# A change to a kernel

A Trainium2 kernel in Tile for eight cores. Each change is traced through the code before it is run; then its result is given, and at the end why.

## The inputs

From the reference program:

~~~python
D_MODEL = 1024
BATCH = 1
SEQ = 128
DEPTH = 2
DEC_BATCH = 1
DEC_SEQ = 256
PAST_LEN = 128
GRID_W = 64
N_EVEN = (DEPTH + 1) // 2
N_ODD = DEPTH // 2
D_CONV = D_MODEL // 2
CONV_W = 3
MLA_HEADS = 8
NOPE_DIM = 64
ROPE_DIM = 32
V_DIM = (D_MODEL // 2) // MLA_HEADS
QK_DIM = NOPE_DIM + ROPE_DIM
Q_RANK = 3 * D_MODEL // 8
KV_RANK = D_MODEL // 4
AX_FREQS = ROPE_DIM // 4
ROPE_BASE = 10000.0
Q_BLOCK = 128
EV_SPLITS = [D_CONV, 2 * D_CONV, 3 * D_CONV, 3 * D_CONV + Q_RANK, 3 * D_CONV + Q_RANK + KV_RANK]
EV_IN = 3 * D_CONV + Q_RANK + KV_RANK + ROPE_DIM
EV_MIX = D_CONV + MLA_HEADS * V_DIM
CHUNK = 128
D_GM = D_MODEL
GM_GROUPS = 8
GM_CH = D_GM // GM_GROUPS
N_EXPERTS = 16
N_GROUPS = 4
EXP_PER_GROUP = N_EXPERTS // N_GROUPS
TOP_K = 2
D_EXPERT = D_MODEL // 4
EPS = 1e-6
kernel_name = "hybrid_flow_prefix_conv_mla_gmlp_moe"
_drawn_inputs = setup_float32
def setup_float32(seed: int = 0) -> dict:
    key = jax.random.key(0)
    ks = iter(jax.random.split(key, 40))
    nrm = lambda shape, sc: jax.random.normal(next(ks), shape, jnp.float32) * sc
    D = D_MODEL
    return {
        "x_prompt": nrm((BATCH, SEQ, D), 1.0),
        "x_sample": nrm((DEC_BATCH, DEC_SEQ, D), 1.0),
        "cache_ckv": nrm((DEC_BATCH, N_EVEN, PAST_LEN, KV_RANK), 1.0),
        "cache_krope": nrm((DEC_BATCH, N_EVEN, PAST_LEN, ROPE_DIM), 1.0),
        "c": nrm((DEC_BATCH, D), 1.0),
        "c_ctx": nrm((D,), 1.0),
        "w_ada": nrm((DEPTH, D, 6 * D), 0.5 * D ** -0.5),
        "b_ada": nrm((DEPTH, 6 * D), 0.02),
        "g_mix": 1.0 + nrm((DEPTH, D), 0.02),
        "g_ffn": 1.0 + nrm((DEPTH, D), 0.02),
        "g_final": 1.0 + nrm((D,), 0.02),
        "ev_w_in": nrm((N_EVEN, D, EV_IN), D ** -0.5),
        "conv_w": nrm((N_EVEN, CONV_W, D_CONV), CONV_W ** -0.5),
        "q_norm_g": 1.0 + nrm((N_EVEN, Q_RANK), 0.02),
        "w_q_up": nrm((N_EVEN, Q_RANK, MLA_HEADS * QK_DIM), Q_RANK ** -0.5),
        "kv_norm_g": 1.0 + nrm((N_EVEN, KV_RANK), 0.02),
        "w_kv_up": nrm((N_EVEN, KV_RANK, MLA_HEADS * (NOPE_DIM + V_DIM)), KV_RANK ** -0.5),
        "ev_w_out": nrm((N_EVEN, EV_MIX, D), EV_MIX ** -0.5),
        "gm_w_in": nrm((N_ODD, D, 2 * D_GM), D ** -0.5),
        "gm_v_g": 1.0 + nrm((N_ODD, D_GM), 0.02),
        "gm_w_s": nrm((N_ODD, GM_GROUPS, CHUNK, CHUNK), CHUNK ** -0.5),
        "gm_b_s": 1.0 + nrm((N_ODD, GM_GROUPS, CHUNK), 0.02),
        "gm_w_out": nrm((N_ODD, D_GM, D), D_GM ** -0.5),
        "router_w": nrm((D, N_EXPERTS), D ** -0.5),
        "router_b": nrm((N_EXPERTS,), 0.01),
        "moe_w1": nrm((DEPTH, N_EXPERTS, D, D_EXPERT), D ** -0.5),
        "moe_w3": nrm((DEPTH, N_EXPERTS, D, D_EXPERT), D ** -0.5),
        "moe_w2": nrm((DEPTH, N_EXPERTS, D_EXPERT, D), D_EXPERT ** -0.5),
    }
def setup_float32(seed=0):
    import zlib
    import numpy as np
    out = dict(_drawn_inputs(seed))
    spreads = {}
    factors = {'cache_krope': 3.249,
     'g_final': 2.916,
     'q_norm_g': 8.0,
     'kv_norm_g': 3.053,
     'gm_v_g': 2.997,
     'gm_b_s': 3.735}
    for name, (base, spread) in spreads.items():
        noise = np.random.default_rng([zlib.crc32(name.encode()), seed]).standard_normal(out[name].shape)
        drawn = base * np.exp(spread * noise) if base else spread * noise
        out[name] = __import__('jax').numpy.asarray(drawn.astype(out[name].dtype))
    for name, factor in factors.items():
        out[name] = (out[name] * factor).astype(out[name].dtype)
    return out
def setup_inputs():
    return {k: jnp.asarray(v).astype(jnp.bfloat16) for k, v in setup_float32(0).items()}
~~~

## The kernel

This version passes the check below. Parts that the changes do not touch are left out, as marked.

~~~python
import numpy as np
from concourse import mybir
import concourse.bass as bass
BF = mybir.dt.bfloat16
F32 = mybir.dt.float32
HF = mybir.dt.float16
AF = mybir.ActivationFunctionType
OP = mybir.AluOpType
X = mybir.AxisListType.X
EPS = 1e-6
SC = 96.0 ** -0.5
C8 = ("core_a", "core_b", "hbm")
def input_shard_spec():
    return {
        "c": (None, C8),
        "c_ctx": (C8,),
        "w_ada": (None, C8, None),
        "conv_w": (None, None, C8),
        "w_kv_up": (None, None, C8),
        "gm_v_g": (None, C8),
        "gm_w_s": (None, C8, None, None),
        "gm_b_s": (None, C8, None),
# ... lines 23 to 41 left out
def kernel(tc, ins, outs):
    nc = tc.nc
    V, S, P, G, SP = nc.vector, nc.scalar, nc.tensor, nc.gpsimd, nc.sync
# ... lines 45 to 47 left out
    for a in range(4):
        for i in range(4):
            for j in range(4):
                tri[:, a * 16 + i * 4 + j] = 1.0 if j < i else 0.0
    tri_dram = nc.inline_tensor(tri, name="tri_table")
    eye_np = np.zeros((128, 192), np.float32)
# ... lines 54 to 69 left out
    def dep(inst, on):
        if on is not None:
            tc.add_manual_dep(
                inst.ins, on.ins.name,
                mybir.DependencyInfo(mybir.DependencyClass.Sync, mybir.DependencyReason.DATA),
                reason="order bulk load")
        return inst
    def after(inst, on):
        if on is not None:
            tc.add_manual_dep(
                inst.ins, on.ins.name,
                mybir.DependencyInfo(mybir.DependencyClass.NoSync, mybir.DependencyReason.DATA),
                reason="issue order")
        return inst
    def tables(name, on=None):
        return after(S.preload_act_table_set(name), on)
    with tc.sbuf_pool(name="sb", bufs=1) as sb, tc.sbuf_pool(name="wk", bufs=2) as wk, \
            tc.psum_pool(name="pa", bufs=4) as pa, tc.psum_pool(name="pb", bufs=2) as pb, \
            tc.psum_pool(name="pc", bufs=1) as pcp, \
            tc.manual_schedule(engines={
                mybir.EngineType.SP, mybir.EngineType.Pool, mybir.EngineType.PE,
                mybir.EngineType.DVE, mybir.EngineType.Activation}):
        def T(shape, dt, name, tag=None):
            return sb.tile(shape, dt, name=name, tag=tag or name)
        def PA(dt=F32, shape=(128, 384)):
            return pa.tile(list(shape), dt, tag="pa", name="pat")
        def PB(dt=F32, shape=(128, 384)):
            return pb.tile(list(shape), dt, tag="pb", name="pbt")
        cv = T([128, 2], BF, "cv")
        S.dma_start(out=cv[:, 1:2], in_=ins["c"][0].unsqueeze(1))
        G.dma_start(out=cv[:, 0:1], in_=ins["c_ctx"][:].unsqueeze(1))
        tables("natural_log_exp_and_others")
        eye = T([128, 192], F32, "eye")
        wada = [T([128, 6144], BF, "wada0", "wA"), None]
        for a, b in ((0, 768), (768, 2048)):
            SP.dma_start(out=wada[0][:, a:b], in_=ins["w_ada"][0, :, a:b])
        SP.dma_start(out=eye[:], in_=eye_dram[:])
        xo = T([48, 1024], BF, "xo")
        gid = G.partition_id()
        G.dma_start(out=xo[16:48, :], in_=ins["x_sample"][0, bass.ds(gid * 32, 32), :])
        G.dma_start(out=xo[0:16, :], in_=ins["x_prompt"][0, bass.ds(gid * 16, 16), :])
        ckc = T([128, 256], BF, "ckc")
        G.dma_start(out=ckc[:], in_=ins["cache_ckv"][0, 0])
        krc = T([128, 64], BF, "krc")
        G.dma_start(out=krc[:, 0:32], in_=ins["cache_krope"][0, 0])
        vrs = {}
        vrow = {}
        def vload(q, nm, ap, n):
            vrs[nm] = T([n, 128], BF, "vr_" + nm)
            q.dma_start(out=vrs[nm][:], in_=ap)
        br = T([96, 128], BF, "br")
        SP.dma_start(out=br[:], in_=ins["b_ada"].rearrange("l (k p) -> (l k) p", p=128))
        vload(SP, "g_mix", ins["g_mix"].rearrange("l (k p) -> (l k) p", p=128), 16)
        wi = T([128, 8, 672], BF, "wi", "wB")
        def load_win(lo, n, hs_, on=None):
            for h in hs_:
                dep(SP.dma_start(out=wi[:, 4 * h:4 * h + 4, lo:lo + n],
                             in_=ins["ev_w_in"][0, 512 * h:512 * h + 512, 1536 + lo:1536 + lo + n].rearrange("(k p) m -> p k m", p=128)), on if h == hs_[0] else None)
        load_win(384, 288, (0,))
        pid = SP.partition_id()
        load_win(384, 288, (1,))
        ropeo = T([128, 48], F32, "ropeo")
        def rsqrt(out, ssq, n):
            S.activation(out=out, in_=ssq, func=AF.Ln, scale=1.0 / n, bias=epst[0:out.shape[0], :])
            return S.activation(out=out, in_=out, func=AF.Exp, scale=-0.5)
        pay = [32, 64, 96]
        ada_s = [T([128, n], F32, "ada_s%d" % i) for i, n in enumerate(pay)]
        ada_r = [T([128, 8, n], F32, "ada_r%d" % i) for i, n in enumerate(pay)]
        md = [T([128, 48, 2], F32, "md%d" % l) for l in range(2)]
        kvs = T([128, 6, 48], HF, "kvs")
        kvr = T([128, 8, 6, 48], HF, "kvr")
        qs = T([128, 8, 48], F32, "qs")
        qr = T([128, 8, 48], F32, "qr")
        mix = [T([128, 8, 48], HF, "mix%d" % l, "mix") for l in range(2)]
        mixr = [T([128, 8, 48], HF, "mixr%d" % l) for l in range(2)]
        hs = [[T([128, 4, 48], HF, "hs%d%d" % (i, h)) for h in range(2)] for i in range(4)]
        hall = [[T([128, 8, 4, 48], HF, "hall%d%d" % (i, h)) for h in range(2)] for i in range(4)]
        cs = [T([16, 48], HF, "cs%d" % l) for l in range(2)]
        crv = [T([16, 8, 48], HF, "crv%d" % l) for l in range(2)]
        ys = [[None] * 4 for l in range(2)]
        yr = [[T([128, 8, 2, 48], HF, "yr%d%d" % (l, i)) for i in range(4)] for l in range(2)]
        sq_s = T([128, 3], F32, "sq_s")
# ... lines 152 to 155 left out
        with tc.collective(replica_groups=groups, shared_outs=[t[:] for t in shared], sems=28) as cc:
# ... lines 157 to 168 left out
            def send(out, in_, **kw):
                s = sems.pop(0)
                n = cc.remote_dma_broadcast_einops(out, in_, remote_sem=s, **kw)
                cc.wait_inc(s, n, acquire=[out])
                return cc.last_trigger
            def send_h(i):
                return [send(hall[i][h][:], hs[i][h][:], repeat="R p k c -> S p R k c") for h in range(2)]
            def flat(t):
                return t[:].rearrange("p k c -> p (k c)")
            def r8(ps):
                return ps.rearrange("p (r c) -> p r c", r=8)
            def split(hi, lo, src):
                a = S.copy(out=hi, in_=src)
                return a, V.tensor_tensor(out=lo, in0=src, in1=hi, op=OP.subtract)
            SEG = ((1, slice(16, 48), 32), (0, slice(0, 16), 16))
            zs = T([128, 384], BF, "zs")
            V.memset(zs[:], 0.0)
            def busy(n):
                ps = PB()
                for _ in range(n):
                    P.matmul(ps[:], lhsT=zs[:, 0:128], rhs=zs[:], start=True, stop=True)
            ce = T([128, 2], F32, "ce")
            S.activation(out=ce[:], in_=cv[:], func=AF.Exp, scale=-1.0)
            V.tensor_scalar(out=ce[:], in0=ce[:], scalar1=1.0, scalar2=None, op0=OP.add)
            V.reciprocal(out=ce[:], in_=ce[:])
            c32 = T([128, 2], F32, "c32")
            V.tensor_tensor(out=c32[:], in0=ce[:], in1=cv[:], op=OP.mult)
            cT = T([128, 2, 2], HF, "cT")
            V.tensor_copy(out=cT[:, 0, :], in_=c32[:])
            V.tensor_tensor(out=cT[:, 1, :], in0=c32[:], in1=cT[:, 0, :], op=OP.subtract)
            ident = T([128, 128], BF, "ident")
            V.tensor_copy(out=ident[:], in_=eye[:, 0:128])
            V.tensor_copy(out=idh[:], in_=eye[:, 0:128])
            def ada(i, l, b0, nb):
                pm = PB()
                for m in range(nb):
                    P.matmul(pm[:, 4 * m:4 * m + 4], lhsT=wada[l][:, (b0 + m) * 128:(b0 + m + 1) * 128],
                             rhs=cT[:].rearrange("p a b -> p (a b)"), start=True, stop=True)
                ada.red = V.tensor_reduce(out=ada_s[i][:].rearrange("p (m v) -> p m v", v=2),
                                          in_=pm[:, 0:4 * nb].rearrange("p (m h v) -> p m v h", h=2, v=2), axis=X, op=OP.add)
                return send(ada_r[i][:], ada_s[i][:], repeat="R p f -> S p R f")
            def ada_sum(i, l, b0, nb):
                m = md[l][:, b0:b0 + nb, :]
                V.tensor_reduce(out=m.rearrange("p m v -> p (m v)"), in_=ada_r[i][:].rearrange("p r f -> p f r"), axis=X, op=OP.add)
                V.tensor_tensor(out=m, in0=m, in1=bt[:, l * 48 + b0:l * 48 + b0 + nb].unsqueeze(2).broadcast_to([128, nb, 2]), op=OP.add)
            tr_a0 = ada(0, 0, 0, 16)
            xown = [T([128, 4, 48], F32, "xown%d" % h, "xA%d" % h) for h in range(2)]
            pxo = []
            for h in range(2):
                ps = PA()
                for k in range(4):
                    P.matmul(ps[:, k * 48:(k + 1) * 48], lhsT=xo[:, (4 * h + k) * 128:(4 * h + k + 1) * 128], rhs=ident[0:48, 0:48],
                             start=True, stop=True)
                pxo.append(ps)
            wkv = T([128, 2, 128], BF, "wkv")
            G.dma_start(out=wkv[:], in_=ins["w_kv_up"][0].rearrange("(k p) m -> p k m", p=128))
            vload(G, "kvg", ins["kv_norm_g"].rearrange("l (k p) -> (l k) p", p=128), 2)
            vload(G, "qg", ins["q_norm_g"].rearrange("l (k p) -> (l k) p", p=128), 3)
            cw = T([3, 64], BF, "cw")
            G.dma_start(out=cw[:], in_=ins["conv_w"][0])
            kr3 = krc[:].rearrange("p (o a h f) -> p o a h f", o=2, a=2, h=2)
            G.tensor_copy(out=kr3[:, 1, :, 0, :], in_=kr3[:, 0, :, 1, :])
            G.tensor_scalar(out=kr3[:, 1, :, 1, :], in0=kr3[:, 0, :, 0, :], scalar1=-1.0, scalar2=None, op0=OP.mult)
            def rstd_begin():
                return pcp.tile([128, 48], F32, tag="pc0", name="pss_")
            def sq_act(x, n):
                sq = wk.tile([128, 4, 48], HF, name="sqo")
                S.activation(out=sq[:, 0:n], in_=x, func=AF.Square)
                return sq
            def sq_mm(ps, sq, n0, n, total=8, tok=False):
                for k in range(n):
                    if tok:
                        P.matmul(ps[0:48, 0:1], lhsT=sq[:, k, :], rhs=ones[:, 0:1], start=(n0 + k == 0), stop=(n0 + k == total - 1))
                        continue
                    P.matmul(ps[:], lhsT=ones[:], rhs=sq[:, k, :], start=(n0 + k == 0), stop=(n0 + k == total - 1))
            def rstd_end(ps, n=1024):
                r = wk.tile([128, 48], F32, name="rso")
                rsqrt(r[:], ps[:], n)
                return r
            def tokbc(r, n=8):
                return r[:].unsqueeze(1).broadcast_to([128, n, 48])
            def k4c(ps, n=4):
                return ps.rearrange("p (k c) -> p k c", k=n)
            sqx = [sq_act(k4c(pxo[0][:, 0:192]), 4)]
            xb = wk.tile([128, 4, 48], HF, name="sqo")
            V.tensor_copy(out=flat(xb), in_=pxo[1][:, 0:192])
            V.tensor_tensor(out=xb[:], in0=xb[:], in1=xb[:], op=OP.mult)
            sqx.append(xb)
            psx = rstd_begin()
            for h in range(2):
                sq_mm(psx, sqx[h], 4 * h, 4)
            rx = rstd_end(psx)
            dep(SP.dma_start(out=ropeo[:], in_=rope_dram[bass.ds(pid, 1)].rearrange("o p c -> (o p) c")), ada.red)
            load_win(0, 384, (0, 1))
            wqr = T([128, 3, 768], BF, "wqr", "hid")
            for k in range(3):
                SP.dma_start(out=wqr[:, k], in_=ins["w_q_up"][0, k * 128:(k + 1) * 128, :])
            vt = T([128, 48], F32, "vt")
            bt = T([128, 96], F32, "bt")
            cwt = T([64, 3], F32, "cwt")
            def vmake(nms):
                c0 = vmake.n
                ps = PB()
                for nm in nms:
                    n = vrs[nm].shape[0]
                    vrow[nm] = (vmake.n, vmake.n + n)
                    P.matmul(ps[:, vmake.n:vmake.n + n], lhsT=vrs[nm][:], rhs=ident[0:n, 0:n], start=True, stop=True)
                    vmake.n += n
                V.tensor_copy(out=vt[:, c0:vmake.n], in_=ps[:, c0:vmake.n])
            vmake.n = 0
            def vec(nm, l=0, n=8):
                a, _ = vrow[nm]
                return vt[:, a + l * n:a + (l + 1) * n]
            pvr = PB()
            P.matmul(pvr[:, 128:224], lhsT=br[:], rhs=ident[0:96, 0:96], start=True, stop=True)
            V.tensor_copy(out=bt[:], in_=pvr[:, 128:224])
            vmake(["g_mix"])
            busy(9)
            def gains(l, kind, g, name):
                A = T([128, 8, 2], F32, name)
                V.scalar_tensor_tensor(out=A[:], in0=md[l][:, kind * 8:kind * 8 + 8, :], scalar=1.0,
                                       in1=vec(g, l).unsqueeze(2).broadcast_to([128, 8, 2]), op0=OP.add, op1=OP.mult)
                return A
            def widen(src, name):
                w = T([128, 8, 48], F32, name, name[:2])
                G.tensor_copy(out=w[:, :, 0:16], in_=src[:, :, 0:1].broadcast_to([128, 8, 16]))
                G.tensor_copy(out=w[:, :, 16:48], in_=src[:, :, 1:2].broadcast_to([128, 8, 32]))
                return w
            def mod(l, kind):
                return md[l][:, kind * 8:(kind + 1) * 8, :]
            xr = [T([128, 4, 48], F32, "xr%d" % h, "xa%d" % h) for h in range(2)]
            for h in range(2):
                V.tensor_tensor(out=xr[h][:], in0=k4c(pxo[h][:, 0:192]), in1=tokbc(rx, 4), op=OP.mult)
            ada_sum(0, 0, 0, 16)
            A0 = gains(0, 1, "g_mix", "A0m")
            h0 = [T([128, 4, 48], F32, "h0%d" % h, "h32%d" % h) for h in range(2)]
            h0l = [T([128, 4, 48], HF, "h0l%d" % h) for h in range(2)]
            for o in range(2):
                for j, sl, n in SEG:
                    for h in range(2):
                        kb = slice(4 * h, 4 * h + 4)
                        (V if j else G).tensor_tensor(
                            out=h0[h][:, :, sl], in0=(h0 if o else xr)[h][:, :, sl],
                            in1=(mod(0, 0) if o else A0[:])[:, kb, j:j + 1].broadcast_to([128, 4, n]), op=OP.add if o else OP.mult)
            for h in range(2):
                S.copy(out=hs[0][h][:], in_=h0[h][:])
            for h in range(2):
                hs_c = V.tensor_tensor(out=h0l[h][:], in0=h0[h][:], in1=hs[0][h][:], op=OP.subtract)
            send(hall[0][0][:], hs[0][0][:], repeat="R p k c -> S p R k c")
            for h in range(2):
                S.copy(out=flat(xown[h]), in_=pxo[h][:, 0:192])
            wr = T([128, 8, 64], BF, "wr")
            V.tensor_copy(out=wr[:].rearrange("p k (o f) -> p k o f", o=2), in_=wi[:, :, 640:672].unsqueeze(2).broadcast_to([128, 8, 2, 32]))
            def bulk(dst, src, on=None):
                dep(SP.dma_start(out=dst, in_=src), on)
            def proj2(ps, w, lo, n):
                for j, t in enumerate((hs[0], h0l)):
                    for k in range(8):
                        P.matmul(ps, lhsT=w[:, k, lo:lo + n], rhs=t[k // 4][:, k % 4, :], start=(j == 0 and k == 0), stop=(j == 1 and k == 7))
            pkv = PA()
            for m in range(2):
                proj2(pkv[:, m * 48:(m + 1) * 48], wi, 384 + m * 128, 128)
            sqk = sq_act(k4c(pkv[:, 0:96], 2), 2)
            pkr = PA()
            proj2(pkr[64:128, 0:48], wr, 0, 64)
            vmake(["kvg", "qg"])
            pskv = rstd_begin()
            sq_mm(pskv, sqk, 0, 2, 2)
            rkv = rstd_end(pskv, 256)
            pq = PA()
            for m in range(3):
                proj2(pq[:, m * 48:(m + 1) * 48], wi, m * 128, 128)
            wq = T([128, 24, 128], BF, "wq", "w13_1")
            wc = T([128, 8, 3, 64], BF, "wc", "wgu")
            def load_wc(i, on):
                bulk(wc[:, :, i, :], ins["ev_w_in"][0, :, bass.ds(pid * 64 + i * 512, 64)].rearrange("(k p) m -> p k m", p=128), on)
            load_wc(1, None)
            V.tensor_tensor(out=kv32[64:128, 2, :], in0=pkr[64:128, 0:48], in1=ropeo[64:128, :], op=OP.mult)
            kvg = vec("kvg", 0, 2)
            for j in range(2):
                V.scalar_tensor_tensor(out=kv32[:, j, :], in0=pkv[:, j * 48:(j + 1) * 48], scalar=kvg[:, j:j + 1], in1=rkv[:],
                                       op0=OP.mult, op1=OP.mult)
            S.copy(out=kvs[:, 0:3, :], in_=kv32[:])
            q32 = T([128, 3, 48], F32, "q32")
            V.tensor_tensor(out=q32[:], in0=k4c(pq[:, 0:144], 3),
                            in1=vec("qg", 0, 3).unsqueeze(2).broadcast_to([128, 3, 48]), op=OP.mult)
            kv_i = V.tensor_tensor(out=kvs[:, 3:6, :], in0=kv32[:], in1=kvs[:, 0:3, :], op=OP.subtract)
            tr_kv = send(kvr[:], kvs[:], repeat="R p f c -> S p R f c")
            send(hall[0][1][:], hs[0][1][:], repeat="R p k c -> S p R k c")
            qhl = T([128, 2, 3, 48], HF, "qhl")
            split(qhl[:, 0], qhl[:, 1], q32[:])
            sqq = sq_act(k4c(pq[:, 0:144], 3), 3)
            kT = T([128, 2, 512], HF, "kT")
            vv = T([128, 4, 64], HF, "vv")
            ckT = T([128, 2, 128], HF, "ckT")
            pck = PB()
            for k in range(2):
                P.matmul(pck[:, k * 128:(k + 1) * 128], lhsT=ckc[:, k * 128:(k + 1) * 128], rhs=ident[:], start=True, stop=True)
            S.copy(out=ckT[:].rearrange("p k c -> p (k c)"), in_=pck[:, 0:256])
            pck2 = pcp.tile([128, 384], F32, tag="pc1", name="pck2")
            P.matmul(pck2[64:128, 0:128], lhsT=krc[:], rhs=ident[:], start=True, stop=True)
            for k in range(2):
                P.matmul(pck2[0:64, 0:128], lhsT=wkv[:, k, 0:64], rhs=ckT[:, k, :], start=(k == 0), stop=(k == 1))
            S.copy(out=kT[:, 0, 384:512], in_=pck2[:, 0:128])
            for k in range(2):
                P.matmul(pck2[:, 128:192], lhsT=ckT[:, k, :], rhs=wkv[:, k, 64:128], start=(k == 0), stop=(k == 1))
            P.matmul(pck2[0:64, 192:195], lhsT=cw[:], rhs=ident[0:3, 0:3], start=True, stop=True)
            S.copy(out=vv[:, 3, :], in_=pck2[:, 128:192])
            for k in range(3):
                src = wqr[:, k].rearrange("p (h m) -> p h m", h=8)
                dst = wq[:, 8 * k:8 * k + 8]
                V.tensor_copy(out=dst[:, :, 0:96], in_=src)
                V.tensor_copy(out=dst[:, :, 96:128], in_=src[:, :, 64:96])
            V.tensor_tensor(out=kT[:, 1, 384:512], in0=pck2[:, 0:128], in1=kT[:, 0, 384:512], op=OP.subtract)
            V.tensor_copy(out=cwt[:], in_=pck2[0:64, 192:195])
            busy(3)
            pqu = PA()
            for h in range(8):
                for j in range(2):
                    for k in range(3):
                        P.matmul(pqu[:, h * 48:(h + 1) * 48], lhsT=wq[:, k * 8 + h, :], rhs=qhl[:, j, k, :],
                                 start=(j == 0 and k == 0), stop=(j == 1 and k == 2))
                if h == 1:
                    psq = rstd_begin()
                    sq_mm(psq, sqq, 0, 3, 3)
            rq = rstd_end(psq, 384)
            tq = T([128, 48], F32, "tq")
            V.tensor_tensor(out=tq[:], in0=rq[:], in1=ropeo[:], op=OP.mult)
            qf_i = V.tensor_tensor(out=qs[:], in0=pqu[:].rearrange("p (h c) -> p h c", h=8), in1=tokbc(tq), op=OP.mult)
            tr_q = send(qr[:], qs[:], rearrange="R p S h -> S p R h")
            load_wc(2, qf_i)
            load_wc(0, None)
            wo = [T([128, 8, 1024], BF, "wo0", "wo"), None]
            for i in range(4):
                bulk(wada[0][:, 2048 + 1024 * i:3072 + 1024 * i], ins["w_ada"][0, :, 2048 + 1024 * i:3072 + 1024 * i],
                     None)
            first = None
            for h in range(4):
                cols = slice(h * 256, (h + 1) * 256)
                for p in range(2):
                    bulk(wo[0][64 * p:64 * p + 64, :, cols],
                         ins["ev_w_out"][0, 512 * p:512 * p + 512, cols].rearrange("(k p) m -> p k m", p=64), first)
                    first = None
            for q, nm, ap, n in ((G, "g_ffn", ins["g_ffn"].rearrange("l (k p) -> (l k) p", p=128), 16),
                                 (G, "g_fin", ins["g_final"].rearrange("(k p) -> k p", p=128), 8),
                                 (G, "vg", ins["gm_v_g"][:, :], 1)):
                vload(q, nm, ap, n)
            rw = T([128, 8, 16], BF, "rw")
            G.dma_start(out=rw[:], in_=ins["router_w"].rearrange("(k p) e -> p k e", p=128))
            rb = T([48, 16], BF, "rb")
            G.dma_start(out=rb[:], in_=ins["router_b"][:].partition_broadcast(48))
            trit = T([48, 64], F32, "trit")
            G.dma_start(out=trit[:], in_=tri_dram[:])
            eself = T([16, 2, 128], F32, "eself", "bt_")
            G.dma_start(out=eself[:], in_=esel_dram[bass.ds(gid, 1)].rearrange("o e (a m) -> (o e) a m", a=2))
            w2 = [None] * 2
            w13t = [[None] * 2 for _ in range(2)]
            def load_moe13(l, e, on):
                t = T([128, 2, 8, 256], BF, "w13_%d%d" % (l, e), "w13_%d" % e)
                w13t[l][e] = t
                for h in range(2):
                    rows = slice(512 * h, 512 * h + 512)
                    for j, nm in ((0, "moe_w1"), (1, "moe_w3")):
                        bulk(t[:, j, 4 * h:4 * h + 4], ins[nm][l, e, rows].rearrange("(k p) f -> p k f", p=128), on)
                        on = None
            def load_moe2(l, on):
                w2[l] = T([128, 2, 2, 1024], BF, "w2_%d" % l, "wB")
                for e in range(2):
                    for h in range(2):
                        bulk(w2[l][:, e, h], ins["moe_w2"][l, e, h * 128:(h + 1) * 128, :], on)
                        on = None
            wcf = wc[:].rearrange("p k i c -> p k (i c)")
            def projc(i):
                ps = PA()
                for k in range(8):
                    P.matmul(r8(ps[0:64, :]), lhsT=wcf[:, k, i * 64:(i + 1) * 64], rhs=hall[0][k // 4][:, :, k % 4, :],
                             start=(k == 0), stop=(k == 7))
                return ps
            pk = PA()
            n = 0
            for j in range(2):
                for k in range(2):
                    P.matmul(r8(pk[0:64, :]), lhsT=wkv[:, k, 0:64], rhs=kvr[:, :, 3 * j + k, :], start=(n == 0), stop=(n == 3))
                    n += 1
            for j in range(2):
                P.matmul(r8(pk[64:128, :]), lhsT=sel[64:128, :], rhs=kvr[64:128, :, 3 * j + 2, :], start=(j == 0), stop=(j == 1))
            pvT = PB()
            n = 0
            for j in range(2):
                for k in range(2):
                    P.matmul(r8(pvT[0:64, :]), lhsT=wkv[:, k, 64:128], rhs=kvr[:, :, 3 * j + k, :], start=(n == 0), stop=(n == 3))
                    n += 1
            pcg = projc(1)
            cg = T([64, 384], F32, "cg", "sgt")
            qT = T([128, 2, 384], HF, "qT")
            qseg = ((slice(128, 384), slice(16, 48)), (slice(0, 128), slice(0, 16)))
            split(kT[:, 0, 0:384], kT[:, 1, 0:384], pk[:])
            for o, c in qseg:
                S.copy(out=r8(qT[:, 0, o]), in_=qr[:, :, c])
                V.tensor_tensor(out=r8(qT[:, 1, o]), in0=qr[:, :, c], in1=r8(qT[:, 0, o]), op=OP.subtract)
            vT = T([64, 384], HF, "vT")
            S.copy(out=r8(vT[:, 0:128]), in_=r8(pvT[0:64, :])[:, :, 0:16])
            S.copy(out=r8(vT[:, 128:384]), in_=r8(pvT[0:64, :])[:, :, 16:48])
            S.copy(out=cg[:], in_=pcg[0:64, :])
            po = pcp.tile([128, 384], F32, tag="pc1", name="po")
            psc = {}
            tiles = (1, 2, 0)
            nks = {0: 128, 1: 384, 2: 384}
            def score(t, pairs, n):
                pss = psc[t]
                for a, b in pairs:
                    ql = qT[:, a, t * 128:(t + 1) * 128]
                    kk = r8(kT[:, b, 0:384])
                    if t == 0:
                        P.matmul(r8(pss[:, 0:128]), lhsT=ql, rhs=kk[:, :, 0:16], start=(n == 0), stop=(n == 2))
                    else:
                        P.matmul(r8(pss[:, 0:256]), lhsT=ql, rhs=kk[:, :, 16:48], start=(n == 0), stop=(n == 2))
                    n += 1
            for t in tiles:
                psc[t] = PA()
            for t in (1, 2):
                for n, (a, b) in enumerate(((0, 0), (1, 0), (0, 1))):
                    P.matmul(psc[t][:, 256:384], lhsT=qT[:, a, t * 128:(t + 1) * 128], rhs=kT[:, b, 384:512],
                             start=(n == 0), stop=(n == 2))
                score(t, ((0, 0), (1, 0), (0, 1)), 0)
            score(0, ((0, 0), (1, 0), (0, 1)), 0)
            st = {}
            def sm_a(t):
                nk = nks[t]
                mx = wk.tile([128, 1], F32, name="mx")
                V.tensor_reduce(out=mx[:], in_=psc[t][:, 0:nk], axis=X, op=OP.max)
                nm = wk.tile([128, 1], F32, name="nm")
                V.tensor_scalar(out=nm[:], in0=mx[:], scalar1=-SC, scalar2=None, op0=OP.mult)
                pe = T([128, 384], HF, "pe%d" % t)
                sm = wk.tile([128, 1], F32, name="sm")
                S.activation(out=pe[:, 0:nk], in_=psc[t][:, 0:nk], func=AF.Exp, bias=nm[:], scale=SC, accum_out=sm[:])
                st[t] = [pe, sm]
            def sm_b(t):
                nk = nks[t]
                pe, sm = st[t]
                ri = wk.tile([128, 1], F32, name="ri")
                V.reciprocal(out=ri[:], in_=sm[:])
                V.tensor_scalar(out=pe[:, 0:nk], in0=pe[:, 0:nk], scalar1=ri[:], scalar2=None, op0=OP.mult)
                ppt = PB(HF, (128, 384))
                for j in range(nk // 128):
                    P.transpose(ppt[:, j * 128:(j + 1) * 128], pe[:, j * 128:(j + 1) * 128], idh[:])
                pT = T([128, 384], HF, "pT%d" % t)
                S.copy(out=pT[:, 0:nk], in_=ppt[:, 0:nk])
                st[t].append(pT)
            def sm_c(t):
                vt0 = 0 if t == 0 else 1
                nk = nks[t]
                for j in range(nk // 128):
                    P.matmul(po[64:128, t * 128:(t + 1) * 128], lhsT=vv[:, vt0 + j, :], rhs=st[t][2][:, j * 128:(j + 1) * 128],
                             start=(j == 0), stop=(j == nk // 128 - 1))
            pvi = projc(2)
            sm_a(1)
            sm_a(2)
            sm_a(0)
            pvv = PB(HF, (128, 3, 64))
            for t in range(3):
                P.transpose(pvv[:, t, :], vT[:, t * 128:(t + 1) * 128], idh[0:64, 0:64])
            sm_b(1)
            S.copy(out=vv[:, 0:3, :], in_=pvv[:])
            sm_b(2)
            pb_ = projc(0)
            for sl, o, m in ((slice(0, 16), 1, 128), (slice(16, 48), 131, 256)):
                V.tensor_tensor(out=r8(cvp[:, o:o + m]), in0=r8(pvi[0:64, :])[:, :, sl], in1=r8(cg[:])[:, :, sl], op=OP.mult)
            cy = T([64, 386], F32, "cy", "ug")
            S.activation(out=cy[:], in_=cvp[:, 0:386], func=AF.Copy, scale=cwt[:, 0:1])
            sm_b(0)
            sm_c(1)
            sm_c(2)
            sm_c(0)
            V.scalar_tensor_tensor(out=cy[:], in0=cvp[:, 1:387], scalar=cwt[:, 1:2], in1=cy[:], op0=OP.mult, op1=OP.add)
            V.scalar_tensor_tensor(out=cy[:], in0=cvp[:, 2:388], scalar=cwt[:, 2:3], in1=cy[:], op0=OP.mult, op1=OP.add)
            for sl, o, m in ((slice(0, 16), 0, 128), (slice(16, 48), 130, 256)):
                V.tensor_tensor(out=mix[0][0:64, :, sl], in0=r8(pb_[0:64, :])[:, :, sl], in1=r8(cy[:, o:o + m]), op=OP.mult)
            for sl, o, m in ((slice(16, 48), 128, 256), (slice(0, 16), 0, 128)):
                S.copy(out=mix[0][64:128, :, sl], in_=r8(po[64:128, o:o + m]))
            tr_m0 = send(mixr[0][:], mix[0][:], rearrange="R p S f -> S p R f")
            load_moe13(0, 0, tr_m0)
            ada(1, 0, 16, 32)
            busy(8)
            ada_sum(1, 0, 16, 32)
            vmake(["g_ffn", "g_fin", "vg"])
            g2 = widen(mod(0, 2), "g2_0")
            Af = widen(gains(0, 4, "g_ffn", "A0f"), "Af0")
# ... lines 557 to 601 left out
            def router(l, h32):
                pr = PB()
                for k in range(8):
                    P.matmul(pr[0:48, 0:16], lhsT=h32[k // 4][:, k % 4, :], rhs=rwf[:, k, :], start=(k == 0), stop=(k == 7))
                sg = wk.tile([48, 16], F32, name="sg")
# ... lines 607 to 610 left out
                se = wk.tile([48, 16], F32, name="se")
                V.tensor_tensor(out=se[:], in0=sg[:], in1=rbf[:], op=OP.add)
                s4 = se[:].rearrange("p (g e) -> p g e", e=4)
                pm = wk.tile([48, 4, 2], F32, name="pm")
                s22 = se[:].rearrange("p (g a b) -> p g a b", a=2, b=2)
                V.tensor_tensor(out=pm[:], in0=s22[:, :, :, 0], in1=s22[:, :, :, 1], op=OP.max)
                pa_ = wk.tile([48, 4, 2], F32, name="pa_")
                V.tensor_tensor(out=pa_[:], in0=s22[:, :, :, 0], in1=s22[:, :, :, 1], op=OP.add)
                t1 = wk.tile([48, 4], F32, name="t1")
                V.tensor_tensor(out=t1[:], in0=pm[:, :, 0], in1=pm[:, :, 1], op=OP.add)
                t2 = wk.tile([48, 4], F32, name="t2")
                V.tensor_reduce(out=t2[:], in_=pa_[:], axis=X, op=OP.max)
                gs = wk.tile([48, 4], F32, name="gs")
                V.tensor_tensor(out=gs[:], in0=t1[:], in1=t2[:], op=OP.max)
                def beaten(v, n, name):
# ... lines 626 to 628 left out
                    a = wk.tile(shp, F32, name="bt_a" + name)
                    b = wk.tile(shp, F32, name="bt_b" + name)
# ... lines 631 to 635 left out
                    r = wk.tile([48, n, 4], F32, name="bt_r" + name)
# ... lines 637 to 640 left out
                gm = wk.tile([48, 4], F32, name="gm")
                V.tensor_scalar(out=gm[:], in0=gr[:, 0, :], scalar1=0.5, scalar2=None, op0=OP.is_lt)
                w = wk.tile([48, 4, 4], F32, name="wsel")
# ... lines 644 to 646 left out
                den = wk.tile([48, 1], F32, name="den")
                V.tensor_reduce(out=den[:], in_=w[:].rearrange("p g e -> p (g e)"), axis=X, op=OP.add)
                V.reciprocal(out=den[:], in_=den[:])
                cw_ = wk.tile([48, 16], HF, name="cw_")
# ... lines 651 to 653 left out
            def moe(l, h32, last, post):
# ... lines 655 to 658 left out
                def flush():
                    for f, sa in pend:
                        V.tensor_tensor(out=hid[:, f, :], in0=sa[:], in1=pcb[f // 2][:], op=OP.mult)
                    del pend[:]
                pcb = []
                for f in range(4):
# ... lines 665 to 670 left out
                    for n, (ps, j, k) in enumerate(order):
                        P.matmul(r8(ps[:]), lhsT=wt[:, j, k, fs], rhs=ha[k // 4][:, :, k % 4, :], start=(k == 0), stop=(k == 7))
                        if f == 1 and n == 7:
                            pct = PB(HF, (16, 48))
                            P.transpose(pct[:], cw_[:], idh[0:48, 0:48])
                            V.tensor_copy(out=cs[l][:], in_=pct[:])
# ... lines 677 to 681 left out
                    if f == 2:
                        for e in range(2):
                            pe_ = pcp.tile([128, 384], F32, tag="pc%d" % e, name="pcb")
                            P.matmul(pe_[:], lhsT=esel[:, e, :], rhs=crv[l][:].rearrange("e r c -> e (r c)"), start=True, stop=True)
                            pcb.append(pe_)
                    if f >= 2:
# ... lines 688 to 690 left out
                def w2mm(d, js):
                    if d not in pd:
                        pd[d] = PA()
                    for j in js:
                        P.matmul(pd[d][:], lhsT=w2[l][:, j // 2, j % 2, d * 128:(d + 1) * 128], rhs=hid[:, j, :],
                                 start=(j == 0), stop=(j == 3))
# ... lines 697 to 699 left out
                for d in range(8):
                    q, o = d // 2, d % 2
                    if o == 0:
                        ys[l][q] = T([128, 8, 2, 48], HF, "ys%d%d" % (l, q), "ys%d" % q)
                    w2mm(d, (3,) if d < 3 else range(4))
                    yd, pr = ys[l][q][:, :, o, :], r8(pd[d][:])
                    if d < 7:
                        (V.tensor_copy if o else S.copy)(out=yd, in_=pr)
                    else:
                        S.copy(out=yd[:, 0:4], in_=pr[:, 0:4])
                        V.tensor_copy(out=yd[:, 4:8], in_=pr[:, 4:8])
                    if o == 1:
# ... lines 712 to 714 left out
            def moe_sum(l, xprev, gate, name, tok=False):
# ... lines 716 to 718 left out
                for i in range(4):
                    h, q = i // 2, i % 2
                    ps = PB()
                    for r in range(8):
                        P.matmul(ps[:, 0:96], lhsT=idh[:], rhs=yr[l][i][:, r].rearrange("p d c -> p (d c)"),
# ... lines 724 to 733 left out
            busy(8)
            h32, tr_h1 = modulated(x1, ps1, Af, Bf, 1, True)
            load_moe13(0, 1, tr_h1[1])
            esel = T([16, 2, 128], HF, "esel")
# ... lines 738 to 748 left out
            def loads1():
                wada[1] = T([128, 6144], BF, "wada1", "wA")
                for i in range(6):
                    bulk(wada[1][:, i * 1024:(i + 1) * 1024], ins["w_ada"][1, :, i * 1024:(i + 1) * 1024])
                load_moe2(0, None)
                SP.dma_start(out=wgv[:], in_=ins["gm_w_in"][0, :, bass.ds(pid * 128 + 1024, 128)].rearrange("(k p) m -> p k m", p=128))
                SP.dma_start(out=wgu[:], in_=ins["gm_w_in"][0, :, bass.ds(pid * 128, 128)].rearrange("(k p) m -> p k m", p=128))
                SP.dma_start(out=wsl[:], in_=ins["gm_w_s"][0, 0])
                SP.dma_start(out=bsb[:], in_=ins["gm_b_s"][0, 0].partition_broadcast(128))
                wo[1] = T([128, 8, 1024], BF, "wo1", "wo")
                for h in range(8):
                    bulk(wo[1][:, h], ins["gm_w_out"][0, h * 128:(h + 1) * 128, :])
            def post0():
                ada_sum(2, 1, 0, 48)
                m1["A1m"] = gains(1, 1, "g_mix", "A1m")
                m1["A1f"] = gains(1, 4, "g_ffn", "A1f")
                m1["Am"] = widen(m1["A1m"], "Am1")
                m1["Bm"] = widen(mod(1, 0), "Bm1")
# ... lines 767 to 775 left out
            h1 = hall[2]
            pst = PB(HF, (128, 384))
            for k in range(2):
                P.transpose(pst[:, k * 128:(k + 1) * 128], sk[:, k, :], idh[:])
            P.transpose(pst[:, 256:288], sk[64:96, 2, :], idh[64:96, 64:96])
            sto = T([128, 288], BF, "sto")
            S.copy(out=sto[:], in_=pst[:, 0:288])
            SP.dma_start(out=outs[2][0, 0], in_=sto[:, 0:256])
            SP.dma_start(out=outs[3][0, 0], in_=sto[:, 256:288])
            pws = PB(BF, (128, 128))
            P.transpose(pws[:], wsl[:], ident[:])
            S.copy(out=wsT[:], in_=pws[:])
            busy(10)
            pvt, put = PA(), PA()
            def mmg(ps, w, ks):
                for k in ks:
                    P.matmul(r8(ps[:]), lhsT=w[:, k, :], rhs=h1[k // 4][:, :, k % 4, :], start=(k == 0), stop=(k == 7))
# ... lines 793 to 801 left out
            V.tensor_tensor(out=vsq[:], in0=vgT[:], in1=vgT[:], op=OP.mult)
            pq1 = PB()
            for t in range(3):
                P.matmul(pq1[:, t:t + 1], lhsT=vsq[:, t * 128:(t + 1) * 128], rhs=ones[:, 0:1], start=True, stop=True)
            sq_i = V.tensor_copy(out=sq_s[:], in_=pq1[:, 0:3])
            send(sq_r[:], sq_s[:], repeat="R p f -> S p R f")
# ... lines 808 to 810 left out
            tables("natural_log_exp_and_others")
            pvn = PB(HF, (128, 384))
            for t in range(3):
                P.transpose(pvn[:, t * 128:(t + 1) * 128], vgT[:, t * 128:(t + 1) * 128], idh[:])
# ... lines 815 to 820 left out
            for t in (1, 2, 0):
                V.tensor_scalar(out=vn[:, t, :], in0=pvn[:, t * 128:(t + 1) * 128], scalar1=vr2[:, t:t + 1], scalar2=None, op0=OP.mult)
                P.matmul(psp[:, t * 128:(t + 1) * 128], lhsT=vn[:, t, :], rhs=wsT[:], start=True, stop=True)
            sgt = T([128, 3, 128], F32, "sgt")
            V.scalar_tensor_tensor(out=sgt[:], in0=psp[:].rearrange("p (t c) -> p t c", t=3), scalar=vec("vg", 0, 1),
# ... lines 826 to 833 left out
            busy(8)
            h32b, tr_h3 = modulated(x3, ps3, m1["Af"], m1["Bf"], 3, True)
            load_moe2(1, tr_h3[1])
            moe(1, h32b, lambda: None, lambda: None)
            x4, ps4 = moe_sum(1, x3, m1["g5"], "x4", True)
            yf = []
            for h in range(2):
# ... lines 841 to 845 left out
            for h in range(2):
                pf = PB(BF, (48, 512))
                for k in range(4):
                    P.transpose(pf[:, k * 128:(k + 1) * 128], yf[h][:, k, :], ident[:])
                if h:
                    V.tensor_scalar(out=fin_s[h][:], in0=pf[:], scalar1=r[:], scalar2=None, op0=OP.mult)
                else:
                    S.activation(out=fin_s[h][:], in_=pf[:], func=AF.Copy, scale=r[:])
                send(fin_r[h][:], fin_s[h][:], repeat="R p f -> S p R f")
# ... lines 855 to 859 left out
~~~

## The check

Each version is built for the chip and then run in the instruction-level simulator with its race detector on. The run must end, and the outputs must be finite and agree with the reference within bounds. A version can fail by a data race, a semaphore race, a deadlock, NaN or inf, wrong values, a read of memory that it has not written, or a refusal by the build. The simulator fills memory that was never written with NaN and refuses most reads of bytes that still belong to an earlier tile. Tile gives a tile its slot at its first write; tiles of one tag take their slots in the order in which the code first writes them, while other ready work may be reordered; a deadlock over slots is found when the kernel is built.

## Change 1, to the kernel above

~~~diff
--- before.py
+++ after.py
@@ -108,10 +108,6 @@
         gid = G.partition_id()
         G.dma_start(out=xo[16:48, :], in_=ins["x_sample"][0, bass.ds(gid * 32, 32), :])
         G.dma_start(out=xo[0:16, :], in_=ins["x_prompt"][0, bass.ds(gid * 16, 16), :])
-        ckc = T([128, 256], BF, "ckc")
-        G.dma_start(out=ckc[:], in_=ins["cache_ckv"][0, 0])
-        krc = T([128, 64], BF, "krc")
-        G.dma_start(out=krc[:, 0:32], in_=ins["cache_krope"][0, 0])
         vrs = {}
         vrow = {}
         def vload(q, nm, ap, n):
@@ -226,9 +222,10 @@
             vload(G, "qg", ins["q_norm_g"].rearrange("l (k p) -> (l k) p", p=128), 3)
             cw = T([3, 64], BF, "cw")
             G.dma_start(out=cw[:], in_=ins["conv_w"][0])
-            kr3 = krc[:].rearrange("p (o a h f) -> p o a h f", o=2, a=2, h=2)
-            G.tensor_copy(out=kr3[:, 1, :, 0, :], in_=kr3[:, 0, :, 1, :])
-            G.tensor_scalar(out=kr3[:, 1, :, 1, :], in0=kr3[:, 0, :, 0, :], scalar1=-1.0, scalar2=None, op0=OP.mult)
+            ckc = T([128, 256], BF, "ckc")
+            G.dma_start(out=ckc[:], in_=ins["cache_ckv"][0, 0])
+            krc = T([128, 64], BF, "krc")
+            G.dma_start(out=krc[:, 0:32], in_=ins["cache_krope"][0, 0])
             def rstd_begin():
                 return pcp.tile([128, 48], F32, tag="pc0", name="pss_")
             def sq_act(x, n):
@@ -331,18 +328,32 @@
             sqk = sq_act(k4c(pkv[:, 0:96], 2), 2)
             pkr = PA()
             proj2(pkr[64:128, 0:48], wr, 0, 64)
-            vmake(["kvg", "qg"])
             pskv = rstd_begin()
             sq_mm(pskv, sqk, 0, 2, 2)
             rkv = rstd_end(pskv, 256)
             pq = PA()
             for m in range(3):
                 proj2(pq[:, m * 48:(m + 1) * 48], wi, m * 128, 128)
+            kT = T([128, 2, 512], HF, "kT")
+            vv = T([128, 4, 64], HF, "vv")
+            ckT = T([128, 2, 128], HF, "ckT")
+            pck = PB()
+            for k in range(2):
+                P.matmul(pck[:, k * 128:(k + 1) * 128], lhsT=ckc[:, k * 128:(k + 1) * 128], rhs=ident[:], start=True, stop=True)
             wq = T([128, 24, 128], BF, "wq", "w13_1")
+            def wq_prep(k):
+                src = wqr[:, k].rearrange("p (h m) -> p h m", h=8)
+                dst = wq[:, 8 * k:8 * k + 8]
+                V.tensor_copy(out=dst[:, :, 0:96], in_=src)
+                V.tensor_copy(out=dst[:, :, 96:128], in_=src[:, :, 64:96])
             wc = T([128, 8, 3, 64], BF, "wc", "wgu")
             def load_wc(i, on):
                 bulk(wc[:, :, i, :], ins["ev_w_in"][0, :, bass.ds(pid * 64 + i * 512, 64)].rearrange("(k p) m -> p k m", p=128), on)
-            load_wc(1, None)
+            for i in (1, 2, 0):
+                load_wc(i, None)
+            wq_prep(0)
+            wq_prep(1)
+            vmake(["kvg", "qg"])
             V.tensor_tensor(out=kv32[64:128, 2, :], in0=pkr[64:128, 0:48], in1=ropeo[64:128, :], op=OP.mult)
             kvg = vec("kvg", 0, 2)
             for j in range(2):
@@ -358,29 +369,8 @@
             qhl = T([128, 2, 3, 48], HF, "qhl")
             split(qhl[:, 0], qhl[:, 1], q32[:])
             sqq = sq_act(k4c(pq[:, 0:144], 3), 3)
-            kT = T([128, 2, 512], HF, "kT")
-            vv = T([128, 4, 64], HF, "vv")
-            ckT = T([128, 2, 128], HF, "ckT")
-            pck = PB()
-            for k in range(2):
-                P.matmul(pck[:, k * 128:(k + 1) * 128], lhsT=ckc[:, k * 128:(k + 1) * 128], rhs=ident[:], start=True, stop=True)
             S.copy(out=ckT[:].rearrange("p k c -> p (k c)"), in_=pck[:, 0:256])
-            pck2 = pcp.tile([128, 384], F32, tag="pc1", name="pck2")
-            P.matmul(pck2[64:128, 0:128], lhsT=krc[:], rhs=ident[:], start=True, stop=True)
-            for k in range(2):
-                P.matmul(pck2[0:64, 0:128], lhsT=wkv[:, k, 0:64], rhs=ckT[:, k, :], start=(k == 0), stop=(k == 1))
-            S.copy(out=kT[:, 0, 384:512], in_=pck2[:, 0:128])
-            for k in range(2):
-                P.matmul(pck2[:, 128:192], lhsT=ckT[:, k, :], rhs=wkv[:, k, 64:128], start=(k == 0), stop=(k == 1))
-            P.matmul(pck2[0:64, 192:195], lhsT=cw[:], rhs=ident[0:3, 0:3], start=True, stop=True)
-            S.copy(out=vv[:, 3, :], in_=pck2[:, 128:192])
-            for k in range(3):
-                src = wqr[:, k].rearrange("p (h m) -> p h m", h=8)
-                dst = wq[:, 8 * k:8 * k + 8]
-                V.tensor_copy(out=dst[:, :, 0:96], in_=src)
-                V.tensor_copy(out=dst[:, :, 96:128], in_=src[:, :, 64:96])
-            V.tensor_tensor(out=kT[:, 1, 384:512], in0=pck2[:, 0:128], in1=kT[:, 0, 384:512], op=OP.subtract)
-            V.tensor_copy(out=cwt[:], in_=pck2[0:64, 192:195])
+            wq_prep(2)
             busy(3)
             pqu = PA()
             for h in range(8):
@@ -391,17 +381,29 @@
                 if h == 1:
                     psq = rstd_begin()
                     sq_mm(psq, sqq, 0, 3, 3)
+            pck2 = pcp.tile([128, 384], F32, tag="pc1", name="pck2")
+            P.matmul(pck2[64:128, 0:128], lhsT=krc[:], rhs=ident[:], start=True, stop=True)
+            for k in range(2):
+                P.matmul(pck2[0:64, 0:128], lhsT=wkv[:, k, 0:64], rhs=ckT[:, k, :], start=(k == 0), stop=(k == 1))
+            for k in range(2):
+                P.matmul(pck2[:, 128:192], lhsT=ckT[:, k, :], rhs=wkv[:, k, 64:128], start=(k == 0), stop=(k == 1))
+            P.matmul(pck2[0:64, 192:195], lhsT=cw[:], rhs=ident[0:3, 0:3], start=True, stop=True)
             rq = rstd_end(psq, 384)
+            S.copy(out=kT[:, 0, 384:512], in_=pck2[:, 0:128])
+            S.copy(out=vv[:, 3, :], in_=pck2[:, 128:192])
             tq = T([128, 48], F32, "tq")
             V.tensor_tensor(out=tq[:], in0=rq[:], in1=ropeo[:], op=OP.mult)
+            kr3 = krc[:].rearrange("p (o a h f) -> p o a h f", o=2, a=2, h=2)
+            G.tensor_copy(out=kr3[:, 1, :, 0, :], in_=kr3[:, 0, :, 1, :])
+            G.tensor_scalar(out=kr3[:, 1, :, 1, :], in0=kr3[:, 0, :, 0, :], scalar1=-1.0, scalar2=None, op0=OP.mult)
             qf_i = V.tensor_tensor(out=qs[:], in0=pqu[:].rearrange("p (h c) -> p h c", h=8), in1=tokbc(tq), op=OP.mult)
+            V.tensor_tensor(out=kT[:, 1, 384:512], in0=pck2[:, 0:128], in1=kT[:, 0, 384:512], op=OP.subtract)
+            V.tensor_copy(out=cwt[:], in_=pck2[0:64, 192:195])
             tr_q = send(qr[:], qs[:], rearrange="R p S h -> S p R h")
-            load_wc(2, qf_i)
-            load_wc(0, None)
             wo = [T([128, 8, 1024], BF, "wo0", "wo"), None]
             for i in range(4):
                 bulk(wada[0][:, 2048 + 1024 * i:3072 + 1024 * i], ins["w_ada"][0, :, 2048 + 1024 * i:3072 + 1024 * i],
-                     None)
+                     kv_i if i == 0 else qf_i if i == 2 else None)
             first = None
             for h in range(4):
                 cols = slice(h * 256, (h + 1) * 256)
~~~

### Trace

**1. The hunks, in order.**
- Hunk 1: the tiles `ckc` [128,256] and `krc` [128,64] and their two Pool-queue loads leave the top. The `krc` load fills columns 0:32 only.
- Hunk 2: the same tiles and loads come back after the `cw` load. The two `kr3` writes, which fill `krc` columns 32:64, leave this place.
- Hunk 3: `vmake(["kvg", "qg"])` moves below `pq`. `kT`, `vv`, `ckT` and the `pck` matmuls (tag `pb`, 2 slots) move above it. `wq_prep(0)` and `wq_prep(1)` enter the DVE stream, and the three `load_wc` calls are issued together.
- Hunk 4: the block of `pck2`, `wq` and `cwt` work goes; the `ckT` copy and `wq_prep(2)` stay.
- Hunk 5: the `pck2` matmuls (tag `pc1`) now follow the `pqu` loop, with their copies after `rstd_end`. The `kr3` writes stand after those matmuls and copies. The old `load_wc(2, qf_i)` and `load_wc(0, None)` go, and the `wada[0]` loads gain `kv_i` and `qf_i` as dependencies.

**2. Hunks 1 and 2: does anything read `ckc` or `krc` between the old place and the new one?**
The printed readers of `ckc` are the `pck` matmuls, and those of `krc` are the `kr3` lines and `P.matmul(pck2[64:128, 0:128], lhsT=krc[:], ...)`. All come after hunk 2's loads. The `ckc` load writes all 256 columns, and `pck` reads k*128:(k+1)*128 for k = 0 and 1, so `ckc` is complete at its reader. `krc` has only half its columns at this point.

**3. Hunk 3: can the `pb` slots lock?**
First writes in code order are `pvr`, the `g_mix` `vmake` tile, the `busy(9)` tile, then `pck`, the second `vmake` tile and the `busy(3)` tile. With two slots, call them s0 and s1:
- - `pvr` s0, `g_mix` s1, `busy(9)` s0, `pck` s1, second `vmake` s0, `busy(3)` whichever of the two frees first.

The last needs `pck` or the second `vmake` tile released; for `pck` this is done by `S.copy(out=ckT[:]..., in_=pck[:, 0:256])`. That copy precedes `busy(3)` in the text. On ACT it stands behind the `kvs` copy, the `qhl` copy and `sqq`. These need `pkv`, `pkr` and `pq`, and the DVE products with `vt`, whose `vmake` matmuls stand on PE before `busy(3)`. No cycle forms.

**4. Hunk 3: is `vec` read before it is filled?**
`vec("kvg", 0, 2)` reads `vrow["kvg"]`, set by the `vmake` call a few lines above. Starting at `vmake.n` = 16 after `g_mix`, `kvg` gets (16, 18) and `qg` (18, 21). `V.tensor_copy(out=vt[:, 16:21], ...)` precedes both readers. `rkv` uses `pskv` and `epst` only. Filled in time.

**5. Hunks 3 and 4: `wq_prep`.**
For k = 0 it writes `wq[:, 0:8]`, for k = 1 `wq[:, 8:16]`, for k = 2 `wq[:, 16:24]`. Each writes columns 0:96 from `src` and 96:128 from `src[:, :, 64:96]`, so all 128 columns are covered. `wqr` was loaded by SP before these lines. The `pqu` loop reads `wq[:, k * 8 + h, :]`, indices 0 to 23, after `wq_prep(2)`. The operands are SBUF bf16 on DVE, as before.

**6. `load_wc` and the SP waits.**
`wc` is first written here under tag `wgu`; indices 1, 2 and 0 fill all three planes, and `projc` reads them later. The removed dependency on `qf_i` was an order for bulk traffic, with no earlier reader of `wc`. The new waits on `kv_i` and `qf_i` concern DVE instructions traced above `bulk(wada[0][:, 2048...])`. Neither DVE instruction reads those `wada` columns, so SP waits for work that does not need this load. Closed by `ada(1, 0, 16, 32)`, the first reader of those columns, far below.

**7. Hunk 5: the `pck2` bank.**
Two `pc1` tiles follow in order, `pck2` then `po`. `po` is first written in `sm_c`, after the copies to `kT`, `vv` and `cwt`. Inside `pck2`, each accumulation group is finished before another starts in the same quadrants: the `krc` matmul on 64:128, the two-step group on 0:64, the pair on [:, 128:192], then the `cw` transpose. The skill page "PSUM — Partial Sum Buffer" states that `first_mm` clears bits over the bank and written quadrants, not data, so completed sums survive. ACT and DVE readers come after all PE writes, and Tile orders same-bank pairs.

**8. Hunk 5: who writes `krc[:, 32:64]` before `lhsT=krc[:]`?**
`krc[:]` is 128 partitions by 64 columns, and all 64 become output partitions 64:128 of `pck2`. The writers under this name are:
- `G.dma_start(out=krc[:, 0:32], ...)`, columns 0:32, ahead of the matmul;
- `kr3[:, 1, :, 0, :]` and `kr3[:, 1, :, 1, :]`. With `o=2, a=2, h=2`, f is 8, so o = 1 is columns 32:64: 32:40 and 48:56 from the first write, 40:48 and 56:64 from the second.

Both Pool writes now stand below the matmul, below `rq`, both `S.copy` lines and `tq`.

**9. Could the scheduler place the Pool writes first?**
Dependencies come from the tile access history in traced order. The matmul is traced as a reader of columns 32:64 with no earlier writer; the later Pool writes are then write-after-read and must wait for it. So the ordering is enforced the wrong way round: the matmul always runs before the columns exist. No printed line clears `krc`, and its tag `krc` is used by this one tile.

**10. What those bytes do.**
Columns 32:64 hold the never-written fill, NaN in the simulator. They land in `pck2[96:128, 0:128]`, are copied by `S.copy(out=kT[:, 0, 384:512], ...)`, and enter the scores of query tiles 1 and 2. If the read itself were let through, NaN would follow there.

**11. Remaining places.**
`cwt` and `kT[:, 1, 384:512]` are still written before `cy` and the matmuls with `rhs=kT[:, b, 384:512]` read them. `tq` and `qs` keep their order. The moved `S.copy` of `vv[:, 3, :]` precedes `sm_c`. `_rope_table`, `moe` and the other omitted parts do not bear on `krc`.

**12. Weighing.**
One fault stands, certain on every schedule: the `pck2` matmul reads 32 columns of `krc` that nothing has written. The read comes before any NaN it would spread, so an unwritten read is forecast first, with NaN as the nearest alternative label.

Verdict before the run: it reads memory that it has not written, or goes out of bounds (chance of passing: 3 in 100).

### Result

The version read memory that it had not written, or went out of bounds.

~~~text
concourse.bass_interp.WorkerFailure: Worker process crashed during simulation: 1 (exit code 1), 2 (exit code 1), 3 (exit code 1), 4 (exit code 1), 5 (exit code 1), 6 (exit code 1), 7 (exit code 1), 8 (exit code 1)
Worker 1 raised RuntimeError: Attempt to read data for sbuf tensor krc_255 (id: 82) accessed memory that's partially uninitialized
(The other workers' errors are in this exception's `raised`, and on stderr.)
~~~

## Trying a fix

Step 8 already found this fault. The message's `krc_255` is the tile `krc`, and "partially uninitialized" matches its columns 32:64, read by `lhsT=krc[:]` while only 0:32 are loaded. The repair puts both `kr3` writes above the `pck2` matmuls but keeps the load late.

~~~diff
--- before.py
+++ after.py
@@ -382,4 +382,7 @@
                     psq = rstd_begin()
                     sq_mm(psq, sqq, 0, 3, 3)
+            kr3 = krc[:].rearrange("p (o a h f) -> p o a h f", o=2, a=2, h=2)
+            G.tensor_copy(out=kr3[:, 1, :, 0, :], in_=kr3[:, 0, :, 1, :])
+            G.tensor_scalar(out=kr3[:, 1, :, 1, :], in0=kr3[:, 0, :, 0, :], scalar1=-1.0, scalar2=None, op0=OP.mult)
             pck2 = pcp.tile([128, 384], F32, tag="pc1", name="pck2")
             P.matmul(pck2[64:128, 0:128], lhsT=krc[:], rhs=ident[:], start=True, stop=True)
@@ -394,7 +397,4 @@
             tq = T([128, 48], F32, "tq")
             V.tensor_tensor(out=tq[:], in0=rq[:], in1=ropeo[:], op=OP.mult)
-            kr3 = krc[:].rearrange("p (o a h f) -> p o a h f", o=2, a=2, h=2)
-            G.tensor_copy(out=kr3[:, 1, :, 0, :], in_=kr3[:, 0, :, 1, :])
-            G.tensor_scalar(out=kr3[:, 1, :, 1, :], in0=kr3[:, 0, :, 0, :], scalar1=-1.0, scalar2=None, op0=OP.mult)
             qf_i = V.tensor_tensor(out=qs[:], in0=pqu[:].rearrange("p (h c) -> p h c", h=8), in1=tokbc(tq), op=OP.mult)
             V.tensor_tensor(out=kT[:, 1, 384:512], in0=pck2[:, 0:128], in1=kT[:, 0, 384:512], op=OP.subtract)
~~~

The two Pool writes fill columns 32:64 from the loaded 0:32 before `P.matmul(pck2[64:128, 0:128], lhsT=krc[:], ...)` is traced, so that matmul waits for them. They need only the `krc` load, and no tile or slot is added. PE now waits on Pool, whose earlier work depends only on PE work traced before, so no cycle shows. What remains is a second fault hidden by the first read, perhaps in the moved `wc` or `wada` loads, which seems unlikely. Chance of passing: 90 in 100.

The patched version passed the check.

The pass confirms that columns 32:64 of `krc` are written before the read and that no second fault showed in the simulator; the patched version was not run on a chip. The patch cures the fault. It keeps the late `ckc` and `krc` loads and gives up only the place of the `kr3` writes below the `pck2` matmuls. Of those matmuls only the one with `lhsT=krc[:]` needs them above it; the others do not read `krc`.

## Why change 1 failed

The deciding rule is that, of a tile's writers, a read waits only for those traced before it, and that a matmul's operand may not be read before it is written; the first half is how Tile orders accesses, the second comes from the check. Before change 1 both `kr3` lines stood far above the matmul. A chip would be harmed too (not run): the code sends whatever those columns hold into `kT[:, 0, 384:512]` and the scores.

The trace in hindsight. The forecast was right, by the true cause. Step 8 decided it, and its column ranges recount correctly. Step 9 closed the escape that reordering might place the Pool writes first.

Step 7 has one false count: "Two `pc1` tiles follow in order". After `pck2` and `po`, `moe` takes more through `tag="pc%d" % e` at e = 1. Step 3's list of `pb` tiles is also wrong: `ada(0, 0, 0, 16)` writes its `pm = PB()` before `pvr`, so the slot names s0 and s1 swap. `busy(3)` still finds a slot, so the conclusion holds. Step 1 says that `wq_prep(2)` stays, but hunk 4 adds that line in place of the removed loop. None of these touches the fault.

The result settles that the read is refused before NaN spreads, as steps 10 and 12 left open. The trace named no second fault, and the patched version bears out the closure on `pb` slots at the build, and those on `wq` and `vec` in the simulator only. Step 11 rests on left-out lines where it says that `_rope_table` and the omitted parts do not bear on `krc`; the printed code cannot show this, but the diagnosis does not need it.

To carry over. When a load, its derived writes and their consumer are moved separately, list for the consumer's full slice which line writes each column range, and check that every such line is traced above it. Here a whole-tile `lhsT=krc[:]` read a half that only the moved `kr3` lines fill.
